# A change to a kernel

A Trainium2 kernel in raw Bass. Each change is traced through the code before it is run; then its result is given, and at the end why.

## The inputs

From the reference program:

~~~python
D_MODEL = 1024
BATCH = 1
SEQ = 256
DEPTH = 2
N_MIXERS = 2
ROPE_THETA = 500000.0
ROT_DIM = 16
Q_BLOCK = 128
NORM_EPS = 1e-6
NEG_INF = -1e30
DA_HEAD_DIM = 64
DA_V_DIM = 2 * DA_HEAD_DIM
DA_HEADS = D_MODEL // DA_V_DIM
NSA_HEAD_DIM = 64
NSA_HEADS = D_MODEL // NSA_HEAD_DIM
NSA_KV_GROUPS = 2
NSA_HEADS_PER_GROUP = NSA_HEADS // NSA_KV_GROUPS
NSA_CMP_BLOCK = 32
NSA_CMP_STRIDE = 16
NSA_CMP_HIDDEN = 4 * NSA_HEAD_DIM
NSA_SEL_BLOCK = 64
NSA_TOP_N = 16
NSA_WINDOW = 512
NSA_FORCE = 1e4
NSA_IN_DIM = NSA_HEADS * NSA_HEAD_DIM + 6 * NSA_KV_GROUPS * NSA_HEAD_DIM + 3 * NSA_HEADS
MOE_GROUPS = 4
MOE_EXPERTS_PER_GROUP = 8
MOE_EXPERTS = MOE_GROUPS * MOE_EXPERTS_PER_GROUP
MOE_TOP_K = 2
MOE_HIDDEN = D_MODEL // 4
N_MEM = 256
MLSTM_HEADS = 4
MLSTM_HEAD_DIM = D_MODEL // 16
MLSTM_WIDTH = MLSTM_HEADS * MLSTM_HEAD_DIM
MLSTM_CHUNK = 64
MLSTM_CONV = 4
CONF_CHANNELS = D_MODEL // 4
CONF_KERNEL = 31
FOX_HEADS = 8
FOX_HEAD_DIM = D_MODEL // 16
FOX_BLOCK = 128
def setup_inputs(seed=0):
    out = dict(first_inputs(seed))
    for name, value in second_inputs(seed + 1).items():
        if name != "x":
            out[name + "_2"] = value
    return out
def setup_inputs(seed=0):
    import zlib
    import numpy as np
    out = dict(_drawn_inputs(seed))
    spreads = {}
    factors = {'nsa_cmp_pos': 4.171,
     'nsa_cmp_b1': 8.0,
     'moe_b_group': 4.867,
     'moe_b_expert': 2.715,
     'mlstm_conv_b_2': 3.1,
     'mlstm_b_i_2': 64.0,
     'conf_ln_w_2': 3.873,
     'conf_ln_b_2': 2.941,
     'norm_xattn_w_2': 4.175,
     'norm_mem_w_2': 3.564,
     'norm_final_w_2': 8.416,
     'norm_ffn_w_2': 3.726}
    for name, (base, spread) in spreads.items():
        noise = np.random.default_rng([zlib.crc32(name.encode()), seed]).standard_normal(out[name].shape)
        drawn = base * np.exp(spread * noise) if base else spread * noise
        out[name] = __import__('jax').numpy.asarray(drawn.astype(out[name].dtype))
    for name, factor in factors.items():
        out[name] = (out[name] * factor).astype(out[name].dtype)
    return out
~~~

## The kernel

This version passes the check below. Parts that the changes do not touch are left out, as marked.

~~~python
import math
from contextlib import ExitStack
import numpy as np
import concourse.bass as bass
from concourse import mybir
P = 128
D = 1024
T = 256
KC = D // P
NTILE = 256
HID = 256
NEG = -1e30
# ... lines 13 to 29 left out
NFREE = 2048
SETS_ADA = 2 * 6 * D // NFREE
ADA_IN = {"a0": [(1, -2, 2), (1, -1, 4), (1, 0, 6), (1, 1, 8), (2, 3, 3), (2, 4, 6), (2, 5, 8)],
          "a1": [(4, j - 2, j + 1) for j in range(8)] + [(5, j + 8, j + 1) for j in range(8)]}
# ... lines 34 to 53 left out
CONSTS = [("ident", P), ("mean_d", P), ("invfreq", 1), ("eps", 1), ("halfpi", 1), ("mean_128", P), ("mean_64", P),
# ... lines 55 to 62 left out
NCONST = _at
# ... lines 64 to 119 left out
RUNS = [("ada0", "diff_q", "diff_k", "diff_v", "ada1", "ada2", "diff_o", "ada3"), "m0",
        ("nsa_kv", "nsa_q", "cmp", "ada4", "ada5", "nsa_o"), "m1",
        ("mix_in0", "x_v0", "x_k0", "mix_o0", "x_q0", "x_o0", "d0", "mix_in1", "x_v1", "x_k1", "mix_o1", "x_q1",
         "x_o1"), "m2"]
UNITS = {"m0": 9 * LEAD + 9, "m1": 9 * LEAD + 9, "m2": 3 * M2}
# ... lines 125 to 147 left out
def build(nc, t):
    ctx = ExitStack()
    with ctx:
# ... lines 151 to 153 left out
        def S(name):
            if name not in sems:
                sems[name] = ctx.enter_context(nc.semaphore(name))
            return sems[name]
        CON = sb("CON", [P, NCONST])
# ... lines 159 to 204 left out
        NTH = {"m0": 0, "m1": 1, "m2": 2}
        SETS = {"m0": E1, "m1": E1, "m2": E2}
# ... lines 207 to 243 left out
        PSB = [ctx.enter_context(nc.psum_tensor(f"B{i}", [P, 512], F32)) for i in range(8)]
# ... lines 245 to 249 left out
        ADA_COLS = [PSB[1] if i >= 4 else PSB[0] for i in range(SETS_ADA)]
        TAIL_BIG = [False, True, False, True, False, False]
        LNMEAN, LNVAR = PSB[7][:, T:2 * T], PSB[3][:, T:2 * T]
        def con(name, n=None, rows=P):
            a = CAT[name]
            return CON[0:rows, a:a + (n or dict(CONSTS)[name])]
        def col(name, i=0):
            return COLS[:, COL[name] + i:COL[name] + i + 1]
        ident = con("ident")
# ... lines 259 to 304 left out
        def out_bank(tag, p, u):
            pairs = ATTENDED[tag]
            if tag == "a1":
# ... lines 308 to 310 left out
        STAGES = [("a0", diff_pairs()), ("a1", nsa_pairs()), ("ml0", ml_pairs()), ("fx0", fox_pairs()), ("xt0", x_pairs()),
# ... lines 312 to 319 left out
        def score_banks(tag, p):
            return [PSB[0], PSB[3]] if tag == "a1" and p % 2 else [PSB[4], PSB[5]]
# ... lines 322 to 330 left out
        def mods(layer, part, c=None):
# ... lines 332 to 335 left out
        NORMS = {"n0": (X, H, AG[:, 0, :], mods(0, 0)), "m0": (X, H, AG[:, 1, :], mods(0, 3)),
                 "n1": (X, H, AG[:, 2, :], mods(1, 0)), "m1": (X, H, AG[:, 3, :], mods(1, 3)),
# ... lines 338 to 343 left out
        ORDER = ["n0", "m0", "n1", "m1", "f1", "x0", "mem", "xa0", "d0", "x1", "xa1", "m2", "y"]
        FILLED = ["n0", "m0", "n1", "m1", "f1", "x0", "mem", "mem0", "xa0", "d0", "x1", "mem1", "xa1", "m2", "y"]
# ... lines 346 to 349 left out
        BEFORE_NORM = {"diff_o": "m0", "nsa_o": "m1", "mix_o0": "xa0", "x_o0": "d0", "mix_o1": "xa1", "x_o1": "m2"}
# ... lines 351 to 355 left out
        ADA_ROWS = [PT[:, 0, :, :].rearrange("p a t -> p (a t)") if i == 0 else KVTF if i == 3 else SQF[:, 0:512]
                    for i in range(SETS_ADA)]
# ... lines 358 to 364 left out
        CYCLE = {"m0": [("mem", "pre", "low"), ("high", 0, 1), (2, 3, "sq"), (4, 5, 6), ("h", 7, 8), (9, 10, 11)],
                 "m1": [("mem", "pre", "low"), ("high", 0, 1), (2, 3, 4), (5, 6, 7), (8, 9, 10), (11, "sq", "h")]}
        NCYC = len(CYCLE["m0"])
# ... lines 368 to 390 left out
        def _(sp):
            for i in range(4):
                n = sum(k for _, k in ROW_TILES[i])
                sp.dma_start(SQ[0:n, i, 0:P], t[f"rows{i}"]).then_inc(S("rows_in"), 16)
            sp.dma_start(CON[:, 0:NFIRST], t["consts"][:, 0:NFIRST]).then_inc(S("con_in"), 16)
# ... lines 396 to 427 left out
            def wait_lent(tag, u):
# ... lines 429 to 432 left out
                elif u in ("low", "high"):
                    a = {"m0": "a0", "m1": "a1", "m2": "xt1"}[tag]
# ... lines 435 to 460 left out
            def load_triples(tag, src):
# ... lines 462 to 470 left out
                if tag == "m1":
# ... lines 472 to 477 left out
                sp.wait_ge(S("plan"), NTH[tag] + 1)
                final = sp.value_load(ITEMS[0:1, 1:2], min_val=1 + TAIL, max_val=W2 - 1)
                with sp.Fori(0, final) as before:
                    first = sp.value_load(FIRST[0:1, bass.ds(before + 1, 1)], min_val=0, max_val=3 * M2 * (E2 - 1))
                    for u, (c, part) in enumerate(order):
                        load_item(tag, before + 1, u, src[bass.ds(first + (3 * c + part), 1)].rearrange("a p n -> p (a n)"))
            def load_rest():
                sp.dma_start(CON[:, NFIRST:], t["consts"][:, NFIRST:]).then_inc(S("rest_in"), 16)
                sp.dma_start(SMW[:, :], t["small"]).then_inc(S("rest_in"), 16)
                sp.dma_start(RB[:, :, :].rearrange("p a b -> p (a b)"),
                             t["route_b"].to_broadcast([P, 108])).then_inc(S("rest_in"), 16)
                sp.dma_start(PB[:, :], t["pre_b"]).then_inc(S("rest_in"), 16)
                sp.dma_start(W2D[:, :, :, :].rearrange("p a b c -> p (a b c)"), t["cmp_w2"]).then_inc(S("rest_in"), 16)
            for run in RUNS:
                if run == "m2":
                    load_wide(run, t["wf3"])
                elif isinstance(run, str):
                    load_triples(run, t["wf0"] if run == "m0" else t["wf1"])
                else:
                    for name in run:
                        if name == "d0":
                            for c, part in chunk_order(M2):
                                load_unit("d0", (c, part), t["wf2"][3 * c + part])
                        elif name.startswith("ada"):
                            for k in range(KC):
                                load_unit(name, k, t["ada"][KC * int(name[3:]) + k])
                        else:
                            load_group(name)
                            if name == "diff_q":
                                load_rest()
            for r in range(4):
                sp.wait_ge(S("y_out"), r + 1)
                sp.dma_start(t["out"].rearrange("(s p) d -> p s d", p=P)[:, :, r * T:(r + 1) * T],
                             YTOK[:, :, r * T:(r + 1) * T]).then_inc(S("out_done"), 16)
            sp.wait_ge(S("out_done"), 64)
        @block.tensor
        def _(pe):
            def mm(out, lhsT, rhs, start, stop, **kw):
                return nc.tensor.matmul(out, lhsT, rhs, start=start, stop=stop, **kw)
            pe.wait_ge(S("con_in"), 16)
            pe.wait_ge(S("rows_in"), 64)
            for i in range(4):
                n = sum(k for _, k in ROW_TILES[i])
                last = nc.tensor.transpose(PSB[3][:, i * P:i * P + n], SQ[0:n, i, 0:P], ident[0:n, 0:n])
            last.then_inc(S("cols_mm"), 1)
            def turn_in(r):
                src = V if r < 4 else OTOK
                for c in range(2):
                    for s in range(2):
                        cc = 2 * (r % 4) + c
# ... lines 528 to 533 stand in the diff
                if k == 0 and i >= 1:
                    pe.wait_ge(S("ada_copied"), i)
                if k == 0 and i == 5:
                    pe.wait_ge(S("mods"), 5)
                for j in range(4):
                    last = mm(PSB[1][BLK * j:BLK * j + BLK, :], CACT[:, k, :], W[:, slot, 512 * j:512 * j + 512],
                              k == 0, k == KC - 1)
                last.then_inc(S("a_used"), 1)
            def ada_turn(i):
                pe.wait_ge(S("ada_copied"), i + 1)
                if i >= 1:
                    pe.wait_ge(S("mods"), i)
                for b in range(4):
                    last = nc.tensor.transpose(ADA_COLS[i][:, P * b:P * b + P], ADA_ROWS[i][:, P * b:P * b + P], ident)
                last.then_inc(S("ada_cols"), 1)
            def tile_in_two(name, i, src, ks, nk):
                (slot, use), q = USE[AT[name, i]], LIN0[name] + i
                w = W[:, slot, 0:nk * NTILE].rearrange("p (k n) -> p k n", k=nk)
                if ks[0] == 0:
                    pe.wait_ge(S(f"a_in{slot}"), 16 * use)
                    pe.wait_ge(S(f"lin_{OWNER[q - 2]}"), emptied(OWNER[q - 2], q - 2))
                for k in ks:
                    last = mm(PSB[q % 2][:, 0:T], w[:, k, 0:P], src[:, k, :], k == 0, k == nk - 1)
                if ks[-1] == nk - 1:
                    for k in range(nk):
                        last = mm(PSB[q % 2][:, T:2 * T], w[:, k, P:2 * P], src[:, k, :], k == 0, k == nk - 1)
                    last.then_inc(S("a_used"), 1)
            def tile(name, i, src, tokens=False, nk=KC, fresh=None, halfway=None):
                (slot, use), q = USE[AT[name, i]], LIN0[name] + i
                pe.wait_ge(S(f"a_in{slot}"), 16 * use)
                if q >= 2:
                    pe.wait_ge(S(f"lin_{OWNER[q - 2]}"), emptied(OWNER[q - 2], q - 2))
                w = W[:, slot, 0:nk * NTILE].rearrange("p (k n) -> p k n", k=nk)
                for s in range(2):
                    for k in range(nk):
                        if fresh == "heads" and s == 0:
                            pe.wait_ge(S("group_done"), k + 1)
                        elif fresh and s == 0:
                            pe.wait_ge(S("normed"), filled(fresh) - KC + k + 1)
                        o = PSB[q % 2][:, s * T:s * T + T]
                        if tokens:
                            last = mm(o, src[:, k, s * P:s * P + P], w[:, k, :], k == 0, k == nk - 1)
                        else:
                            last = mm(o, w[:, k, s * P:s * P + P], src[:, k, :], k == 0, k == nk - 1)
                    if halfway is not None and s == 0:
                        halfway()
                last.then_inc(S("a_used"), 1)
            def linear(name, src, tokens=False, nk=KC, fresh=None):
                after = BEFORE_NORM.get(name)
                for i in range(NTILES[name]):
# ... lines 584 to 611 left out
            def steps(tag):
                pairs = ATTENDED[tag]
                p0, o0 = BEFORE[tag]
                def scores(p):
                    x = pairs[p]
                    if tag == "a1":
# ... lines 618 to 621 left out
                    bank = score_banks(tag, p)
                    for qt in range(2):
                        kk = x["keys"][qt]
                        for u in range(2):
                            last = mm(bank[u][:, qt * T:qt * T + kk], x["q"][u][:, qt * P:qt * P + P],
                                      x["k"][u][:, 0:kk], True, x["kind"] != "fox")
                        if x["kind"] == "fox":
                            for u in range(2):
                                h = x["h"] + u
                                last = mm(bank[u][:, qt * T:qt * T + kk], con("sel", rows=8)[:, h * P:h * P + P],
                                          PRE[0:8, 9, 0:kk], False, True)
                    if x["kind"] == "ml":
                        for u in range(2):
                            h = x["h"] + u
                            last = mm(MLMASK[u], con("sel", rows=4)[:, h * P:h * P + P],
                                      PRE[0:4, 4, :], True, True)
                    last.then_inc(S("scores"), 1)
                def turn(p):
                    x, a = pairs[p], ATT[:, p % 3]
                    pe.wait_ge(S("weights"), p0 + p + 1)
                    if p:
                        pe.wait_ge(S("turned_out"), p0 + p)
                    for u in x["turns"]:
                        bank = [PSB[6], PSB[2]][u]
                        for kt, kr in enumerate(x["rows"]):
                            for qt in range(2):
                                if full(x, kt, qt):
                                    last = nc.tensor.transpose(bank[0:kr, kt * T + qt * P:kt * T + qt * P + P],
                                                               a[:, u, qt, kt * P:kt * P + kr], ident)
                    last.then_inc(S("turned"), 1)
                def mix(p):
                    x = pairs[p]
                    pe.wait_ge(S("turned_out"), p0 + p + 1)
                    if tag == "a0" and p >= 2:
                        pe.wait_ge(S("group_rms"), 2 * (p - 2) + 1)
                    before = (n_closed(pairs, p - 1) if p else 0) + max(1, len(x["outs"])) - 2
                    if tag == "a1":
                        before += 1
                    if x["first"] and before >= 1:
                        pe.wait_ge(S("outputs"), o0 + before)
                    for kt, kr in enumerate(x["rows"]):
                        q0 = 0 if full(x, kt, 0) else P
                        for u in x["turns"]:
                            last = mm(out_bank(tag, p, u)[x["parts"][u]:x["parts"][u] + x["dv"], q0:T],
                                      x["v"][u][kt], PT[0:kr, u, kt, q0:T], x["first"] and kt == 0,
                                      x["last"] and kt == len(x["rows"]) - 1)
                    last.then_inc(S("mixed"), 1)
                return scores, turn, mix
            def attend(tag):
                scores, turn, mix = steps(tag)
                n = len(ATTENDED[tag])
                scores(0)
                for i, k in ada_units(tag, -1):
                    ada_unit(i, k)
                scores(1)
                for p in range(n):
                    if p + 2 < n:
                        scores(p + 2)
                    for i, k in ada_units(tag, p):
# ... lines 681 to 696 stand in the diff
            def group_mean(tag, matrix, n):
                for r in range(n):
                    pe.wait_ge(S("group_sq"), GROUPED[tag] + r + 1)
                    if r >= 1:
                        pe.wait_ge(S("group_rms"), 2 * (GROUPED[tag] + r) - 1)
                    mm(PSB[3][:, :], con(matrix), SQ[:, 2 * r:2 * r + 2, :].rearrange("p c t -> p (c t)"),
                       True, True).then_inc(S("group_mean"), 1)
            def route(tag, small):
                pe.wait_ge(S("rest_in"), 80)
                a, w = SAT[small]
                for k in range(KC):
# ... lines 708 to 713 stand in the diff
                last.then_inc(S("rl"), 1)
            def ada_route(tag, point):
                if tag == "m0":
                    for k in range(*ADA_ROUTE[point]):
                        ada_unit(3, k)
            def tokens_and_counts(tag):
                sets = SETS[tag]
                for r in range(4):
                    for s in range(2):
                        for c in range(2):
                            last = nc.tensor.transpose(PSB[4 + r][:, s * T + c * P:s * T + c * P + P],
# ... lines 725 to 730 stand in the diff
                mm(PSB[3][:, sets:2 * sets], con("ones"), m0, True, False)
                mm(PSB[3][:, sets:2 * sets], con("tri"), m1, False, True)
                if tag != "m2":
                    mm(PSB[3][0:sets, 3 * sets:3 * sets + 2], m0, con("ones")[:, 0:2], True, False)
                    mm(PSB[3][0:sets, 3 * sets:3 * sets + 2], m1, con("ones")[:, 0:2], False, True)
# ... lines 736 to 741 stand in the diff
                def gather(w):
                    pe.wait_ge(S(f"pick_{tag}"), w + 1)
                    for b in range(2):
                        for k in range(4):
                            for s in range(2):
                                last = mm(PSB[2 + b][:, k * P:k * P + P],
                                          HTOK[:, s, (4 * b + k) * P:(4 * b + k) * P + P],
                                          PICK4[:, s, :, :].rearrange("p i n -> p (i n)"), s == 0, s == 1)
                    last.then_inc(S(f"gath_{tag}"), 1)
                def columns(w):
                    return [(BLK * j, BLK * j + BLK, min(j, 2) if isinstance(w, int) else 2 * (j // 2)) for j in range(4)]
                def gate_up(w, part):
                    units = units3(tag, w, part)
                    pe.wait_ge(*landed3(tag, w, part))
                    for k in range(4):
                        for a, b, j in columns(w):
                            last = mm(PSB[0][a:b, :], HG4[:, 4 * part + k, a:b], units[j][:, 512 * k:512 * k + 512],
                                      part == 0 and k == 0, part == 1 and k == 3)
                    last.then_inc(S(f"f_used_{tag}"), 3)
                def ranks():
                    pe.wait_ge(S("plan_dve"), 3 * NTH[tag] + 1)
                    mm(PSB[7][0:E1, 0:8], con("tri", rows=E1)[:, 0:E1], BS, True, True)
                    mm(PSB[7][0:E1, 8:16], con("ones", rows=E1)[:, 0:E1], BS, True, True).then_inc(S("plan_pe"), 1)
                def by_expert():
                    pe.wait_ge(S("plan_dve"), 3 * NTH[tag] + 2)
                    for i, src in enumerate((POS, CTOK)):
                        for s in range(2):
# ... lines 769 to 774 stand in the diff
                            mm(PSB[7][:, NENT * s:NENT * s + NENT], POSP[:, p, s * P:s * P + P], HOT[:, p, :], p == 0, p == 3)
                    for s in range(2):
                        mm(PSB[7][:, NENT * (2 + s):NENT * (3 + s)], POST[:, T + s * P:T + s * P + P], HOT[:, 4, :], True, True)
                    mm(PSB[7][0:1, 4 * NENT:5 * NENT], con("e3", rows=E1), HOT[:, 4, :], True, True).then_inc(S("plan_pe"), 1)
                def scatter(w):
                    first = isinstance(w, int) and w == 0
                    if first:
                        pe.wait_ge(S("plan"), NTH[tag] + 1)
                    pe.wait_ge(S(f"put_{tag}"), w + 1)
                    for r in range(4):
                        if r % 2 == 0:
                            pe.wait_ge(S(f"ytk_{tag}"), w * 2 + (r // 2 + 1))
                        if r >= 2 or not first:
                            pe.wait_ge(S(f"added_{tag}"), w * 4 + max(r - 1, 0))
                        for c in range(2):
                            k = 2 * r + c
                            last = mm(PSB[7 - r % 2][:, c * T:c * T + T], YTK4[:, k * P:k * P + P], PUT4, True, True)
                        last.then_inc(S(f"spread_{tag}"), 1)
                def triple(w):
                    first = isinstance(w, int) and w == 0
                    pe.wait_ge(S(f"hg_{tag}"), w + 1)
                    gate_up(w, 0)
                    if first:
                        by_expert()
                    gate_up(w, 1)
                    if first:
                        entries()
                    else:
                        scatter(w - 1)
                    pe.wait_ge(S(f"up_{tag}"), w + 1)
                    pe.wait_ge(S(f"pickw_{tag}"), w + 1)
                    if not first:
                        pe.wait_ge(S(f"put_{tag}"), w)
                    for s in range(2):
                        last = nc.tensor.transpose(PSB[1][:, T + s * P:T + s * P + P],
                                                   PICKW4[:, s, :, :].rearrange("p i n -> p (i n)"), ident)
                    last.then_inc(S(f"put_mm_{tag}"), 1)
                    for h in range(2):
                        last = nc.tensor.transpose(PSB[1][:, h * P:h * P + P], ACT4[:, h * P:h * P + P], ident)
                    last.then_inc(S(f"tr_{tag}"), 1)
                    gather(w + 1)
                    units = units3(tag, w, 2)
                    pe.wait_ge(*landed3(tag, w, 2))
                    pe.wait_ge(S(f"at_{tag}"), w + 1)
                    for half in range(2):
                        for h in range(2):
                            for a, b, j in columns(w):
                                c = 1024 * h + 512 * half
                                last = mm(PSB[4 + half][a:b, :], AT4[:, h, a:b], units[j][:, c:c + 512], h == 0, h == 1)
                    last.then_inc(S(f"f_used_{tag}"), 3)
# ... lines 825 to 833 left out
            def moe_wide(tag):
# ... lines 835 to 861 left out
                def turn(w, c, many, before):
# ... lines 863 to 867 left out
                    for q in range(3 if many else 2):
                        last = nc.tensor.transpose(PSB[2 + c % 2][:, q * P:q * P + P], GU[:, c % 2, q * P:q * P + P], ident)
# ... lines 870 to 899 left out
                def put(w):
                    pe.wait_ge(S(f"pickw_{tag}"), w + 1)
                    for q in range(2):
                        for s in range(2):
                            last = nc.tensor.transpose(PSB[6][:, q * T + s * P:q * T + s * P + P], PICKW[:, q, s, :], ident)
# ... lines 905 to 919 left out
                                      False, True, **({"tile_position": (BLK * (k // 2), 0)} if k // 2 == 3 else {}))
# ... lines 921 to 994 left out
                        gate_up(c + 1)
                    down(c)
            def cmp_mlps():
                pe.wait_ge(S("cmpz"), 2)
                for half in range(2):
                    for kv in range(2):
                        slot, use = USE[AT["cmp", 2 * kv + half]]
                        pe.wait_ge(S(f"a_in{slot}"), 16 * use)
                    for m in range(8 * half, 8 * half + 8):
                        for kv in range(2):
                            slot, use = USE[AT["cmp", 2 * kv + half]]
                            z = CMPZ[:, kv].rearrange("p a t -> p (a t)").rearrange("p (m n) -> p m n", m=16)
                            for s in range(2):
                                a, b = BLK * (2 * kv + s), T * (m % 8) + s * P
                                last = mm(PSB[6][a:a + BLK, 0:P], z[:, m, :], W[:, slot, b:b + P], m == 0, m == 15)
                    last.then_inc(S("a_used"), 1 if half == 0 else 3)
                pe.wait_ge(S("cmpz"), 3)
                nc.tensor.transpose(PSB[6][:, P:2 * P], H1ROWS, ident).then_inc(S("cmp_out"), 1)
                pe.wait_ge(S("h1g"), 1)
                for s in range(2):
                    last = mm(PSB[3][:, 0:30], W2D[:, 0, s, :], H1G[:, 0, s, :], s == 0, s == 1)
                for g in range(2):
                    for s in range(2):
                        last = mm(PSB[3][0:15, 64 + 64 * g:128 + 64 * g], H1G[:, 1, s, 15 * g:15 * g + 15],
                                  W2D[:, 1, s, 0:64], s == 0, s == 1)
                last.then_inc(S("cmp_out"), 1)
            pe.wait_ge(S("x_in"), 16)
            for r in range(4):
                turn_in(r)
            norm("n0")
            pe.wait_ge(S("cact"), 1)
            for k in range(KC):
                ada_unit(0, k)
            ada_turn(0)
            tile("diff_q", 0, H, fresh="n0")
            for i in range(1, 4):
                tile("diff_q", i, H)
            pe.wait_ge(S("rest_in"), 80)
            linear("diff_k", H)
            for i in range(4):
                tile("diff_v", i, H, tokens=True)
                rope("r0", rope_pairs(0), (2 * i, 2 * i + 1))
            pe.wait_ge(S("lin_act"), emptied("act", LIN0["diff_v"] + 3))
            for i, k in ada_units("a0", -2):
                ada_unit(i, k)
            pe.wait_ge(S("rope_use"), 8)
            attend("a0")
            linear("diff_o", O, fresh="heads")
            ada_route("m0", "normed")
            route("m0", "route0")
# ... lines 1045 to 1050 stand in the diff
                if i:
                    rope("r1", rope_pairs(1), (i - 1, ))
            a, w = SAT["gates"]
            for k in range(KC):
                last = mm(PSB[2][0:w, T:2 * T], SMW[:, a + k * w:a + k * w + w], H[:, k, :], k == 0, k == KC - 1)
            last.then_inc(S("gates_mm"), 1)
            rope("r1", rope_pairs(1), (3, 4, 5))
            pe.wait_ge(S("gates_out"), 1)
            for s in range(2):
                last = nc.tensor.transpose(PSB[2][:, s * 64:s * 64 + w], GATET[0:w, s * P:s * P + P], ident[0:w, 0:w])
            last.then_inc(S("gates_tr"), 1)
            cmp_mlps()
            pe.wait_ge(S("rope_use"), 14)
            for b in range(2):
                for kt in range(2):
                    last = nc.tensor.transpose(PSB[7][:, (2 * b + kt) * P:(2 * b + kt) * P + P],
                                               K[:, 3 + 2 * b, kt * P:kt * P + P], ident)
            last.then_inc(S("kvt_mm"), 1)
            pe.wait_ge(S("lin_act"), emptied("act", LIN0["nsa_q"] + 3))
            for i, k in ada_units("a1", -2):
                ada_unit(i, k)
            pe.wait_ge(S("cmp_kv"), 2)
            pe.wait_ge(S("kvt"), 1)
# ... lines 1074 to 1079 stand in the diff
            for k in range(KC):
                last = mm(PSB[2][:, 0:T], GAIN2[:, k:k + 1].to_broadcast([P, P]), SQ[:, k, :], k == 0, k == KC - 1)
            last.then_inc(S("mean_sq"), 1)
            pe.wait_ge(S("x_in"), 32)
            for r in range(4, 8):
                turn_in(r)
            for l in range(2):
                if l:
                    norm("x1")
                inn = f"mix_in{l}"
                a, w = SAT[f"pre{l}"]
                for k in range(KC):
                    pe.wait_ge(S("normed"), filled(f"x{l}") - KC + k + 1)
                    for r, (c0, c1) in enumerate(((0, 4), (4, 8), (8, 16))):
                        last = mm(PSB[2][BLK * r:BLK * r + c1 - c0, 0:T], SMW[:, a + k * w + c0:a + k * w + c1], H[:, k, :],
                                  k == 0, k == KC - 1)
                last.then_inc(S("pre_mm"), 1)
                for i in range(4):
                    tile(inn, i, H)
                    if l == 0 and i == 0:
                        norm("mem")
                pe.wait_ge(S("pre_rows"), l + 1)
                for r in range(2):
                    for s in range(2):
                        last = nc.tensor.transpose(PSB[6][:, (2 * r + s) * 4:(2 * r + s) * 4 + 4],
                                                   PRE[0:4, 5 + r, s * P:s * P + P], ident[0:4, 0:4])
# ... lines 1106 to 1111 stand in the diff
                tile(inn, 6, H)
                scores(1)
                pe.wait_ge(S("mcol"), 2 * l + 2)
                turn(0)
                tile(inn, 7, H)
                turn(1)
                mix(0)
                tile(inn, 8, H)
                mix(1)
                tile(inn, 9, H)
                scores, turn, mix = steps(f"fx{l}")
                pe.wait_ge(S("lin_act"), emptied("act", LIN0[inn] + 8))
                scores(0)
                tile(inn, 10, H, tokens=True)
                scores(1)
                group_mean(f"gm{l}", "mean_64", 1)
                tile(inn, 11, H, tokens=True)
                pe.wait_ge(S("lin_act"), emptied("act", LIN0[inn] + 9))
                scores(2)
                turn(0)
                tile(f"x_v{l}", 0, H, tokens=True, fresh=f"mem{l}")
                scores(3)
                pe.wait_ge(S("lin_act"), emptied("act", LIN0[inn] + 11))
                mix(0)
                turn(1)
                tile(f"x_v{l}", 1, H, tokens=True)
                mix(1)
                turn(2)
                pe.wait_ge(S("conv"), l + 1)
                pe.wait_ge(S("outputs"), outputs_of(f"fx{l}", 1))
                for c in range(2):
                    last = mm(LNMEAN, con("mean_256"), LNM[:, c, :], c == 0, c == 1)
                last.then_inc(S("ln_mm"), 1)
                tile(f"x_k{l}", 0, H)
                pe.wait_ge(S("ln_sq"), l + 1)
                mix(2)
                turn(3)
                pe.wait_ge(S("outputs"), outputs_of(f"fx{l}", 2))
                for c in range(2):
                    last = mm(LNVAR, con("mean_256"), SQ[:, 6 + c, :], c == 0, c == 1)
                last.then_inc(S("ln_mm"), 1)
                tile(f"x_k{l}", 1, H)
                pe.wait_ge(S("ln_rs"), 2 * l + 1)
                mix(3)
                pe.wait_ge(S("outputs"), outputs_of(f"fx{l}", 4))
                pe.wait_ge(S("cat"), 2 * l + 2)
                linear(f"mix_o{l}", O)
                scores, turn, mix = steps(f"xt{l}")
                def scores_of_the_first():
                    pe.wait_ge(S("lin_dve"), emptied("dve", LIN0[f"x_q{l}"]))
                    scores(0)
# ... lines 1163 to 1172 stand in the diff
                tile_in_two(f"x_o{l}", 1, O, (0, 1), 4)
                mix(1)
                pe.wait_ge(S("outputs"), outputs_of(f"xt{l}", 4))
                tag = "d0" if l == 0 else "m2"
                tile_in_two(f"x_o{l}", 0, O, (2, 3), 4)
                tile_in_two(f"x_o{l}", 1, O, (2, 3), 4)
                tile(f"x_o{l}", 2, O, nk=4)
                tile(f"x_o{l}", 3, O, nk=4)
                mean_along(tag, 2)
                mean_along(tag, 3)
# ... lines 1183 to 1188 stand in the diff
                pe.wait_ge(S("squares"), 4 * (nth("y") - 1) + j + 1)
                for k in (2 * i, 2 * i + 1):
                    last = mm(PSB[3][:, 0:T], con("mean_d"), SQ[:, k, :], k == 0, k == KC - 1)
            last.then_inc(S("mean_sq"), 1)
            for r in range(4):
                pe.wait_ge(S("normed"), filled("y") - KC + 2 * r + 2)
                for s in range(2):
                    for c in range(2):
                        last = nc.tensor.transpose(PSB[4 + r][:, s * T + c * P:s * T + c * P + P],
                                                   H[:, 2 * r + c, s * P:s * P + P], ident)
                last.then_inc(S("y_tr"), 1)
        @block.scalar
        def _(act):
            fn = nc.scalar.activation
            def lin(name, i, out, func=ACT.Copy):
                act.wait_ge(S("a_used"), AT[name, i] + 1)
                fn(out, two(PSB[(LIN0[name] + i) % 2][:, :]), func).then_inc(S("lin_act"), 1)
            def inverse_root(out, mean, name, count):
                fn(out, mean, ACT.Ln, bias=con("eps")).then_inc(S(name), 1)
                act.wait_ge(S(name), 2 * count - 1)
                fn(out, out, ACT.Exp, scale=-0.5).then_inc(S(name), 1)
            def norm_root(tag):
                act.wait_ge(S("mean_sq"), nth(tag))
                inverse_root(RS[:, 1 if tag == "mem" else 0, :], PSB[3][:, 0:T], "rms", nth(tag))
            def root_tables():
                nc.scalar.add_instruction(mybir.InstLoadActFuncSet(
                    name=nc.get_next_instruction_name(), act_func_set_id=LN_AND_EXP, ins=[], outs=[]))
            def norm_shift(tag):
                _, dst, _, shift = NORMS[tag]
                if shift is not None:
                    for c in range(KC):
                        act.wait_ge(S("scaled"), shifted(tag) + c + 1)
                        fn(dst[:, c, :], SQ[:, c, :], ACT.Identity, bias=shift[:, c:c + 1]).then_inc(
                            S("normed"), 1)
            def norm(tag):
                norm_root(tag)
                norm_shift(tag)
            def copy_in(r):
                act.wait_ge(S("x_tr"), r + 1)
                dst = X if r < 4 else MEM
                fn(dst[:, 2 * (r % 4):2 * (r % 4) + 2, :], two(PSB[4 + r % 4][:, :]), ACT.Copy).then_inc(
                    S("x_cp"), 1)
            def ada_copy(i):
                act.wait_ge(S("a_used"), AT[f"ada{i}", KC - 1] + 1)
                if i >= 1:
                    act.wait_ge(S("ada_cols"), i)
                fn(ADA_ROWS[i], PSB[1][:, :], ACT.Copy).then_inc(S("ada_copied"), 1)
            def steps(tag):
                pairs = ATTENDED[tag]
# ... lines 1238 to 1254 left out
                def transposed(p):
# ... lines 1256 to 1259 left out
                    for u in x["turns"]:
                        bank = [PSB[6], PSB[2]][u]
                        for kt, kr in enumerate(x["rows"]):
                            q0 = 0 if full(x, kt, 0) else P
                            last = fn(PT[0:kr, u, kt, q0:T], bank[0:kr, kt * T + q0:kt * T + T], ACT.Copy)
# ... lines 1265 to 1272 left out
            def attend(tag):
# ... lines 1274 to 1277 left out
                for p in range(n):
# ... lines 1279 to 1282 left out
                    if tag == "a0" and p >= 2:
# ... lines 1284 to 1287 left out
                if tag == "a0":
                    head_root(n - 2)
                outputs(n - 1)
                if tag == "a0":
# ... lines 1292 to 1314 left out
            def moe_triples(tag):
# ... lines 1316 to 1335 left out
                if tag == "m0":
# ... lines 1337 to 1343 left out
            def moe_wide(tag):
# ... lines 1345 to 1355 left out
                def item(w, many, before=None, final=False):
                    if before is not None:
                        put(before)
                    for c in range(n):
# ... lines 1360 to 1364 left out
                        bank = PSB[2 + c % 2]
                        last = fn(A1[:, c % 2, :, 0:FEW],
                                  bank[:, 0:256].rearrange("p (h g n) -> p h g n", h=2, g=2)[:, :, 0, :], ACT.Silu)
                        if many:
                            last = fn(A1[:, c % 2, :, FEW:CAP],
                                      bank[:, 256:320].rearrange("p (h n) -> p h n", h=2), ACT.Silu)
# ... lines 1371 to 1404 left out
            for i in range(4):
                n = sum(k for _, k in ROW_TILES[i])
# ... lines 1407 to 1429 left out
            attend("a0")
            norm("m0")
            route("m0")
            moe_triples("m0")
# ... lines 1434 to 1454 left out
            attend("a1")
            norm("m1")
            route("m1")
            moe_triples("m1")
# ... lines 1459 to 1563 left out
        def _(pool):
# ... lines 1565 to 1593 left out
        def _(dve):
# ... lines 1595 to 1622 left out
            def ada_take(i):
# ... lines 1624 to 1629 left out
                ins.then_inc(S("mods"), 1)
                dve.wait_ge(S("mods"), i + 1)
# ... lines 1632 to 1635 left out
            def rope(tag, pairs):
                for r, (x, _) in enumerate(pairs):
# ... lines 1638 to 1641 left out
            def steps(tag):
                pairs = ATTENDED[tag]
                p0, o0 = BEFORE[tag]
                def front(p):
# ... lines 1646 to 1649 left out
                    bank = score_banks(tag, p)
                    if x["kind"] == "cmp":
                        few, top = a[:, :, :, 0:15], MX[:, p % 2, :, :]
                        for u in range(2):
                            ins = v.scalar_tensor_tensor(out=a[:, u, :, 0:15], in0=two(bank[u][:, :])[:, :, 0:15], scalar=x["scale"],
# ... lines 1655 to 1660 left out
                    for u in range(2):
                        for qt in range(2):
# ... lines 1663 to 1665 left out
                            else:
                                ins = v.tensor_tensor_reduce(
                                    out=a[:, u, qt, 0:kk], in0=bank[u][:, qt * T:qt * T + kk], in1=x["mask"][qt],
# ... lines 1669 to 1716 left out
            def attend(tag):
# ... lines 1718 to 1725 left out
                for p in range(len(pairs)):
                    if tag == "a0" and p >= 2:
                        head_square(p - 2)
                    if tag == "a0" and p >= 3:
# ... lines 1730 to 1734 left out
            def head_square(h):
                dve.wait_ge(S("outputs"), outputs_of("a0", h + 1))
# ... lines 1737 to 1743 left out
            def residual(name, i, gate=None):
                dve.wait_ge(S("a_used"), AT[name, i] + 1)
                bank = PSB[(LIN0[name] + i) % 2]
                if gate is None:
                    ins = v.tensor_tensor(X[:, 2 * i:2 * i + 2, :], two(bank[:, :]), X[:, 2 * i:2 * i + 2, :],
                                          ALU.add)
                else:
                    for s in range(2):
                        c = 2 * i + s
                        ins = v.scalar_tensor_tensor(out=X[:, c, :], in0=bank[:, s * T:s * T + T],
# ... lines 1754 to 1818 left out
            def combine(tag):
                ne = E2 if tag == "m2" else E1
                dve.wait_ge(S("rx"), {"m0": 2, "m1": 4, "m2": 5}[tag])
# ... lines 1822 to 1837 left out
            def add_to_x(r, gate):
                bank = PSB[7 - r % 2]
                if gate is None:
                    return v.tensor_tensor(X[:, 2 * r:2 * r + 2, :], two(bank[:, :]), X[:, 2 * r:2 * r + 2, :], ALU.add)
                for s in range(2):
                    c = 2 * r + s
                    ins = v.scalar_tensor_tensor(out=X[:, c, :], in0=bank[:, s * T:s * T + T],
# ... lines 1845 to 1849 left out
            def moe_triples(tag, gate):
# ... lines 1851 to 1972 left out
                if tag == "m1":
# ... lines 1974 to 1979 left out
            def moe_wide(tag):
# ... lines 1981 to 2086 left out
                def up(w, c, many, before):
# ... lines 2088 to 2092 left out
                    bank = PSB[2 + c % 2]
                    ins = v.tensor_tensor(A2[:, c % 2, :, 0:FEW], A1[:, c % 2, :, 0:FEW],
                                          bank[:, 0:256].rearrange("p (h g n) -> p h g n", h=2, g=2)[:, :, 1, :], ALU.mult)
                    if many:
                        ins = v.tensor_tensor(A2[:, c % 2, :, FEW:CAP], A1[:, c % 2, :, FEW:CAP],
                                              bank[:, 320:384].rearrange("p (h n) -> p h n", h=2), ALU.mult)
# ... lines 2099 to 2189 left out
            attend("a0")
# ... lines 2191 to 2195 left out
            for i in range(4):
                residual("diff_o", i, mods(0, 2))
            norm_apply("m0")
            route("m0", 0, 36)
            moe_triples("m0", mods(0, 5))
# ... lines 2201 to 2228 left out
            attend("a1")
            for i in range(4):
                residual("nsa_o", i, mods(1, 2))
            norm_apply("m1")
            route("m1", 1, 36)
            moe_triples("m1", mods(1, 5))
# ... lines 2235 to 2352 left out
def constants():
    c = {n: np.zeros((P, k), np.float32) for n, k in CONSTS}
    i = np.arange(P)
    c["ident"][i, i] = 1.0
# ... lines 2357 to 2385 left out
    return np.concatenate([c[n] for n, _ in CONSTS], axis=1)
# ... lines 2387 to 2396 left out
    both = np.stack([w.reshape(e, KC, P, m, HID) for w in (gate, up)], axis=4)
# ... lines 2398 to 2400 left out
def lay_out(x):
# ... lines 2402 to 2412 left out
    for i, names in enumerate(ROW_TILES):
        a[f"rows{i}"] = np.concatenate([rows[n] for n, _ in names])
# ... lines 2415 to 2447 left out
    a["ada"] = x["ada_w"].reshape(2, KC, P, 3, NFREE).transpose(0, 3, 1, 2, 4).reshape(SETS_ADA * KC, P, NFREE)
# ... lines 2449 to 2465 left out
~~~

## The check

Each version is built for the chip and then run in the instruction-level simulator with its race detector on. The run must end, and the outputs must be finite and agree with the reference within bounds. A version can fail by a data race, a semaphore race, a deadlock, NaN or inf, wrong values, a read of memory that it has not written, or a refusal by the build. The simulator fills memory that was never written with NaN and refuses most reads of bytes that still belong to an earlier tile.

## Change 1, to the kernel above

~~~diff
--- before.py
+++ after.py
@@ -528,6 +528,9 @@
                         last = nc.tensor.transpose(PSB[4 + r % 4][:, c * T + s * P:c * T + s * P + P],
                                                    src[:, s, cc * P:cc * P + P], ident)
                 last.then_inc(S("x_tr"), 1)
+            def keep_clock(bank, n):
+                for _ in range(n):
+                    mm(PSB[bank][:, 0:T], ident, CON[:, 0:T], True, True)
             def ada_unit(i, k):
                 slot, use = USE[AT[f"ada{i}", k]]
                 pe.wait_ge(S(f"a_in{slot}"), 16 * use)
@@ -681,16 +684,26 @@
                         ada_unit(i, k)
                     for i in ada_ended(tag, p - 2):
                         ada_turn(i)
+                    if tag == "a0" and p >= n - 2:
+                        keep_clock(6, 2)
+                    if tag == "a1" and p >= n - 3:
+                        pe.wait_ge(S("mods"), SETS_ADA)
+                        keep_clock(1, 2)
                     if tag == "a0" and p >= 2:
                         head_mean(p - 2)
                     if p:
                         mix(p - 1)
                     turn(p)
+                keep_clock(6 if tag == "a0" else 1, 2)
                 if tag == "a0":
                     head_mean(n - 2)
                 mix(n - 1)
                 if tag == "a0":
+                    keep_clock(6, 2)
                     head_mean(n - 1)
+                    keep_clock(6, 2)
+                else:
+                    keep_clock(1, 2)
             def head_mean(h):
                 pe.wait_ge(S("group_sq"), h + 1)
                 mm(HEADSQ[h % 2], con("mean_128"), SQ[:, 2 + h % 4, :], True, True).then_inc(S("group_mean"), 1)
@@ -708,6 +721,8 @@
                     pe.wait_ge(S("normed"), filled(tag) - KC + k + 1)
                     last = mm(PSB[2][0:w, 0:T], SMW[:, a + k * w:a + k * w + w], H[:, k, :], k == 0, k == KC - 1)
                 last.then_inc(S("rl_mm"), 1)
+                if tag != "m0":
+                    keep_clock(1, 1)
                 pe.wait_ge(S("rl_out"), NTH[tag] + 1)
                 for s in range(2):
                     last = nc.tensor.transpose(LOGITS[s][:, 0:w], LGT[0:w, s * P:s * P + P], ident[0:w, 0:w])
@@ -725,6 +740,8 @@
                                                        H[:, 2 * r + c, s * P:s * P + P], ident)
                     last.then_inc(S("htok_mm"), 1)
                 ada_route(tag, "tokens")
+                if tag != "m0":
+                    keep_clock(1, 5 if tag == "m1" else 2)
                 pe.wait_ge(S("mask"), NTH[tag] + 1)
                 m0, m1 = MASK[:, 0, 0:sets], MASK[:, 1, 0:sets]
                 mm(PSB[3][:, 0:sets], con("tri"), m0, True, True)
@@ -736,6 +753,8 @@
                 mm(PSB[3][:, 2 * sets:3 * sets], con("ones"), m0, True, False)
                 mm(PSB[3][:, 2 * sets:3 * sets], con("ones"), m1, False, True).then_inc(S("count"), 1)
                 ada_route(tag, "counts")
+                if tag != "m0":
+                    keep_clock(1, 3)
                 pe.wait_ge(S("htok"), 4 * NTH[tag] + 4)
             def moe_triples(tag):
                 tokens_and_counts(tag)
@@ -769,6 +788,8 @@
                             last = nc.tensor.transpose(PSB[7][0:E1, i * T + s * P:i * T + s * P + P], src[:, s, :], ident)
                     last.then_inc(S("plan_pe"), 1)
                 def entries():
+                    if tag == "m1":
+                        keep_clock(6, 2)
                     pe.wait_ge(S("plan_dve"), 3 * NTH[tag] + 3)
                     for s in range(2):
                         for p in range(4):
@@ -1045,6 +1066,7 @@
             moe_triples("m0")
             ada_turn(3)
             norm("n1")
+            keep_clock(7, 4)
             linear("nsa_kv", H, fresh="n1")
             for i in range(4):
                 tile("nsa_q", i, H)
@@ -1074,6 +1096,7 @@
             attend("a1")
             pe.wait_ge(S("outputs"), outputs_of("a1", 8))
             linear("nsa_o", O)
+            keep_clock(1, 4)
             route("m1", "route1")
             moe_triples("m1")
             norm("f1")
@@ -1106,6 +1129,7 @@
                 last.then_inc(S("mcol_mm"), 1)
                 tile(inn, 4, H, tokens=True)
                 tile(inn, 5, H)
+                keep_clock(4, 4)
                 pe.wait_ge(S("qk_ml"), 4 * l + 4)
                 scores, turn, mix = steps(f"ml{l}")
                 scores(0)
@@ -1163,10 +1187,12 @@
                 tile(f"x_q{l}", 0, H, fresh=f"xa{l}")
                 mean_along(f"xa{l}", 3)
                 tile(f"x_q{l}", 1, H, halfway=scores_of_the_first)
+                keep_clock(6, 4)
                 turn(0)
                 pe.wait_ge(S("lin_dve"), emptied("dve", LIN0[f"x_q{l}"] + 1))
                 scores(1)
                 mix(0)
+                keep_clock(6, 5)
                 pe.wait_ge(S("outputs"), outputs_of(f"xt{l}", 2))
                 tile_in_two(f"x_o{l}", 0, O, (0, 1), 4)
                 turn(1)
@@ -1183,6 +1209,7 @@
                 if l == 0:
                     ffn(tag, M2)
                 else:
+                    keep_clock(1, 3)
                     route(tag, "route2")
                     moe_wide(tag)
             for j, i in enumerate((0, 2, 1, 3)):
~~~

### Trace

1. Hunks in order.
- `keep_clock(bank, n)`: `n` matmuls of `ident` by `CON[:, 0:T]` into `PSB[bank][:, 0:T]`, start and stop both True, no wait, no increment.
- `attend`: bank 6 for `a0` when `p >= n - 2`; for `a1` when `p >= n - 3`, a new wait `mods >= SETS_ADA` and bank 1; after the loop bank 6 or 1; two more groups around the last `head_mean`, or bank 1 at the end of `a1`.
- `route`: bank 1 once, m1 and m2.
- `tokens_and_counts`: bank 1, five or two matmuls, then three.
- `entries`: bank 6, m1 only.
- After `norm("n1")`: bank 7. After `linear("nsa_o", O)`: bank 1.
- Mixer loop: bank 4 before `scores(0)` of `ml`; bank 6 twice around the `xt` steps; bank 1 before `route(tag, "route2")`.

2. Operands. `ident` is [128, 128], the moving operand is [128, 256], and the output is 256 fp32 columns, 1 KiB of a 2 KiB bank. All are legal for the tensor engine. `CONST` order starts with `ident` and `mean_d`, both 128 wide, so columns 0 to 255 are those two tables. The queue has passed `con_in` and `rest_in >= 80` before `attend("a0")`, and `load_rest` fills the remaining columns before that, so every byte read is written whatever `NFIRST` is.

3. Does a throwaway matmul damage an open accumulation? The Trainium skill on PSUM says a first matmul clears the written bits of the whole bank on the quadrants written, so columns T to 2T of the same bank matter too. Each site therefore needs no open group anywhere in its bank, and, since two engines on one bank and the same quadrant need an order whatever columns they touch, no pending foreign read there either. PE writes against PE writes land in program order, as the same skill states for matmuls, except two from different row tiles of one tiling mode into one bank and quadrant.

4. `a1`, bank 1. Last user: `ada_unit(5, k)`, then `ada_turn(5)` into `ADA_COLS[5] = PSB[1]`. `SETS_ADA = 2*6*1024/2048 = 6`. `ada_take` increments `mods` after its read, once per set, so `mods >= 6` means set 5 has been read out of bank 1; the ACT copy of the rows precedes `ada_turn(5)` by `ada_copied`. Is bank 1 an attention output? For `a1`, with at most one output per pair, `before` is `n_closed + 1 - 2 + 1 = n_closed`: every earlier output must be drained, which suits one output bank. `out_bank` itself is left out.

5. Can the new wait hang? `ADA_IN["a1"]` ends set 5 at p = 15, and `ada_ended(tag, p - 2)` puts `ada_turn(5)` at p = 17. Three branches of eight head pairs give n = 24, so the wait first stands at p = 21, four trips after its producer. Before it, `scores(23)` has been issued and `turn(20)` is queued, so DVE can finish weights 20 through 22 using `ATT[:, p % 3]`. Nothing that `ada_take(5)` needs is behind the wait. The pair builder is left out, but the loop must reach p = 17 for the old code to run set 5.

6. `a0`, bank 6, the most exposed place. `turn(p)` writes `bank = [PSB[6], PSB[2]][u]` for u in `x["turns"]`, and ACT copies it to `PT`. At p = 6 the order is `scores`, `keep_clock(6, 2)`, `head_mean(4)`, `mix(5)`, and only `mix(5)` waits `turned_out >= p0 + 6`. After the loop, `keep_clock(6, 2)` directly follows `turn(7)`. If diff pairs turn into bank 6, ACT's read of it is unordered with these writes.

7. Which bank do diff pairs use? `mix` starts with `x["first"] and kt == 0` per u; `before = p + 1 - 2` gives one output per pair and two alternating regions. With dv = 128 a second u would restart the same output, so one u is turned and one of banks 6 and 2 is idle during `a0`. The fx waits (`outputs` 1 before `LNMEAN` in bank 7, 2 before `LNVAR` in bank 3) point to 7 and 3 as outputs; 4 and 5 hold scores, 0 and 1 the ada work. The value of `turns` for a diff pair is in left-out lines; no printed line shows 6 in use there, nor shows it free.

8. Route and counts, bank 1. Could `LOGITS` be there, unread when five matmuls land? In m0, `ada_route` runs `ada_unit(3, k)` at "tokens" and "counts", which writes all of `PSB[1]` in exactly the same gap. So the shared `LOGITS` tiles cannot live in bank 1. Counts go to bank 3 and tokens to 4 through 7.

9. After `nsa_o`, bank 1. Tiles alternate banks 0 and 1, and `residual("nsa_o", i)` reads them on DVE. Is the last odd-bank residual finished? `BEFORE_NORM["nsa_o"] = "m1"`, and no PE `norm("m1")` follows, so the mean of squares of the new X is made inside `linear`, whose tail is left out. The printed x_o twin, `mean_along(tag, 2)` and `mean_along(tag, 3)` after the last tiles, has that shape, and the y loop shows the `squares` wait per quarter. Squares need the residual, so the bank is drained. The same two lines order `keep_clock(1, 3)` in the m2 case.

10. Bank 7 after `norm("n1")`. The last use is `scatter` into `PSB[7 - r % 2]`, r = 0 and 2; DVE's `add_to_x` reads it, and the norm's squares come from the X it writes. The PE norm must have consumed those, so the reads have ended.

11. `entries`, bank 6. Before it, bank 6 held token transposes, r = 2; `pe.wait_ge(S("htok"), 4 * NTH[tag] + 4)` has passed. `scatter` fills it only later. `by_expert` stays in bank 7.

12. Bank 4 before ml. For l = 0, `turn_in(4)` wrote it, and `norm("mem")` after tile 0 depends on the copied MEM. For l = 1, the d0 output went through X into `norm("x1")`. The mcol transposes are in bank 6, so they stay untouched.

13. Bank 6 in `xt`. The first group follows fx `mix(3)`, which waited for its `turned_out`. The second follows `mix(0)`, which waits `turned_out >= p0 + 1`, and precedes `turn(1)`: all ACT reads of turn 0 are done.

14. Weighing. No semaphore count changes, no operand is illegal, and results stored in each reused bank are drained on the printed evidence. The riskiest new access is bank 6 in `a0`: were `turns` to name u = 0 there, a race would come first. The arithmetic of step 7 leaves one idle turn bank, and the change consistently picks 6 for `a0` alone at unguarded points while guarding `a1` with a wait, consistent with 6 being idle. Forecast: it passes, with that place as the main doubt.

Verdict before the run: it passes the check (chance of passing: 66 in 100).

### Result

The version passed the check. It also gave the right result on a Trainium2 chip.

## Why change 1 passed

A near version failed with a data race:

~~~text
PsumBankConflict: PSUM bank conflict (core 0): PE WRITE(B7) and the earlier DVE READ(B7) both use PSUM bank 7, partitions 0-31, and nothing orders them: the earlier instruction is DVE instruction #937 and engine PE is only synchronized with DVE instructions through #913.
Prior Instruction I-16682 : DVE TensorCopy wait:S[plan_pe]>=5 out=[dt.float32@BIG_set+6144:[[8192, 32], [1, 512]]] in=[dt.float32@B7_set:[[512, 32], [1, 512]]]  update:S[dve_done]++1
[cut]
~~~

From that version to this one:

~~~diff
--- before.py
+++ after.py
@@ -790,5 +790,5 @@
                 def entries():
                     if tag == "m1":
-                        keep_clock(7, 2)
+                        keep_clock(6, 2)
                     pe.wait_ge(S("plan_dve"), 3 * NTH[tag] + 3)
                     for s in range(2):
~~~

The place most easily broken is `entries()` in m1, where `keep_clock` stands before `pe.wait_ge(S("plan_dve"), 3 * NTH[tag] + 3)`. `by_expert()` has just transposed into `PSB[7][0:E1, ...]` and raised `plan_pe`. With three raises per tag, that raise is the fifth in m1, since NTH is 1 (3 + 2). The near version's message names a DVE TensorCopy that waits `S[plan_pe]>=5` and reads 32 partitions by 512 columns of B7: the copy of those transposes. The tensor queue learns that the copy is over only from `plan_dve >= 6`, and `keep_clock(7, 2)` wrote bank 7 before that wait, so "nothing orders them".

The only line that differs, `keep_clock(6, 2)`, moves the writes to bank 6. Its last printed user before this point is the r = 2 token transpose into `PSB[4 + r]`, and `pe.wait_ge(S("htok"), 4 * NTH[tag] + 4)` has passed by then. `scatter` reaches bank 6 only from the next item on.

The rule comes from the message and the Trainium skill's PSUM page: two engines on one bank and the same 32-partition quadrant need an order, whatever columns they touch. The other groups ran without a conflict. In `a1` the added `pe.wait_ge(S("mods"), SETS_ADA)` precedes the bank 1 writes.

The trace in hindsight. The forecast was right. Step 11 decided the place that the near version broke: bank 6 drained by the `htok` wait, `by_expert` in bank 7. It did not say that bank 7 still awaits a DVE copy there.

Step 6 is false in "At p = 6 the order is `scores`, `keep_clock(6, 2)`": with n = 8, p + 2 = 8 fails `if p + 2 < n`, so no scores are issued in that trip.

Step 7 rested on the left-out `turns` and `out_bank`, and step 14 leaned to bank 6 being idle in `a0`; the pass settles that doubt for the simulator. Steps 4, 5, 9 and 12 also leaned on left-out lines (`out_bank`, the placement of `ada_take`, the tails of `linear` and `mean_along`, the `ffn` banks).

To carry over. When dummy matmuls are put before a wait to fill idle time, list which engine still reads the chosen bank at that point, and check that a wait already passed, not the one that follows, covers that read.
